# A change to a kernel

A Trainium2 kernel in Tile. Each change is traced through the code before it is run; then its result is given, and at the end why.

## The inputs

From the reference program:

~~~python
D_MODEL = 1024
BATCH = 1
SEQ = 1024
DEPTH = 2
DEC_BATCH = 1
DEC_SEQ = 32
PAST_LEN = 1024
CHUNK = 64
PLE_DIM = 256
N_MIXERS = 2
N_SSD = (DEPTH + 1) // 2
N_MLA = DEPTH // 2
EPS = 1e-6
SSD_D_INNER = 2 * D_MODEL
SSD_HEAD_DIM = 64
SSD_HEADS = SSD_D_INNER // SSD_HEAD_DIM
SSD_GROUPS = 8
SSD_HPG = SSD_HEADS // SSD_GROUPS
SSD_STATE = 128
SSD_CONV_W = 4
SSD_CONV_DIM = SSD_D_INNER + 2 * SSD_GROUPS * SSD_STATE
SSD_IN = SSD_D_INNER + SSD_CONV_DIM + SSD_HEADS
SSD_CHUNK = CHUNK
MLA_HEADS = 16
MLA_NOPE = 64
MLA_ROPE = 32
MLA_V = 64
MLA_Q_LORA = 384
MLA_KV_LORA = 256
MLA_QK = MLA_NOPE + MLA_ROPE
MLA_WIDTH = MLA_HEADS * MLA_V
MLA_IN = MLA_Q_LORA + MLA_KV_LORA + MLA_ROPE + MLA_WIDTH
ROPE_BASE = 10000.0
Q_BLOCK = 128
kernel_name = "hybrid_ssd_mla_streaming_step"
F32 = jnp.float32
~~~

The reference program's inputs, by name, type and shape:

~~~text
x_prompt: float32 [1, 1024, 1024]
x_sample: float32 [1, 32, 1024]
cache_conv: float32 [1, 1, 3, 4096]
state_ssm: float32 [1, 1, 32, 64, 128]
cache_kv_latent: float32 [1, 1, 1024, 256]
cache_k_rope: float32 [1, 1, 1024, 32]
p_prompt: float32 [2, 1, 1024, 256]
p_sample: float32 [2, 1, 32, 256]
ln_w: float32 [2, 1024]
ssd_in_w: float32 [1, 1024, 6176]
ssd_conv_w: float32 [1, 4, 4096]
ssd_conv_b: float32 [1, 4096]
ssd_dt_bias: float32 [1, 32]
ssd_A_log: float32 [1, 32]
ssd_D: float32 [1, 32]
ssd_norm_w: float32 [1, 2048]
ssd_out_w: float32 [1, 2048, 1024]
mla_in_w: float32 [1, 1024, 1696]
mla_q_a_norm: float32 [1, 384]
mla_q_b_w: float32 [1, 384, 1536]
mla_kv_a_norm: float32 [1, 256]
mla_kv_b_w: float32 [1, 256, 2048]
mla_q_nope_norm: float32 [1, 64]
mla_q_rope_norm: float32 [1, 32]
mla_k_nope_norm: float32 [1, 64]
mla_k_rope_norm: float32 [1, 32]
mla_out_w: float32 [1, 1024, 1024]
ple_up_w: float32 [2, 256, 1024]
ple_norm_w: float32 [2, 1024]
ple_gate_w: float32 [2, 1024, 1024]
~~~

## The kernel

This version passes the check below. Parts that the changes do not touch are left out, as marked.

~~~python
import math
from contextlib import ExitStack
import numpy as np
import concourse.bass as bass
import concourse.tile as tile
from concourse import mybir
F32 = mybir.dt.float32
F32R = mybir.dt.float32r
AF = mybir.ActivationFunctionType
ALU = mybir.AluOpType
AX = mybir.AxisListType
EPS = 1e-6
BIG = 2.0 ** 100
P = 128
T1 = 1060
RAWB = 6
TILES1 = [(0, 384), (384, 384), (768, 292)]
SMP1 = 1028
T = 1056
HB = [(0, 528), (528, 528)]
SCALE = 96.0 ** -0.5
def _pv_layout():
    off, table = 0, {}
    for name, n in (
        ("lnw0", 8), ("lnw1", 8), ("plen0", 8), ("plen1", 8), ("cw", 128), ("cb", 32),
        ("cache", 96), ("D", 16), ("snw", 16), ("qan", 3), ("kvan", 2), ("qn", 1), ("qr", 1),
        ("qrs", 1), ("kn", 1), ("krn", 1), ("krs", 1), ("dtb", 1), ("alog", 1),
    ):
        table[name] = (off, n)
        off += n
    return table, off
PV, NPV = _pv_layout()
def layout(inp):
    f = lambda a: np.ascontiguousarray(np.asarray(a), dtype=np.float32)
    g = {k: np.asarray(v) for k, v in inp.items()}
    A = {}
# ... lines 37 to 41 left out
    cols = []
# ... lines 43 to 47 left out
    def put(name, a):
        o, n = PV[name]
        a = np.asarray(a)
        pv[: a.shape[0], o : o + n] = a.reshape(a.shape[0], n)
# ... lines 52 to 66 left out
    put("qn", np.tile(g["mla_q_nope_norm"][0], 2)[:, None])
    put("kn", np.tile(g["mla_k_nope_norm"][0], 2)[:, None])
    swap = lambda v: np.concatenate([v[16:], v[:16]])
    put("qr", np.tile(g["mla_q_rope_norm"][0], 4)[:, None])
    put("qrs", np.tile(swap(g["mla_q_rope_norm"][0]), 4)[:, None])
# ... lines 72 to 87 left out
    qh = qb.reshape(3, P, 16, 96)
# ... lines 89 to 98 left out
    A["wq32"] = f(np.tile(wq[None], (32, 1)))
# ... lines 100 to 103 left out
    bd = np.zeros((3, P, P), np.float32)
    bd[0] = np.kron(np.eye(2), np.ones((64, 64)))
    bd[1] = np.kron(np.eye(4), np.ones((32, 32)))
# ... lines 107 to 112 left out
    A["cosT"] = f(np.tile(cT, (4, 1)))
    A["sinT"] = f(np.tile(sT, (4, 1)))
# ... lines 115 to 128 left out
OUTS = {
# ... lines 130 to 137 left out
def bc_last(ap, n):
    return ap.unsqueeze(len(ap.shape)).to_broadcast(list(ap.shape) + [n])
def bc_mid(ap, n):
    return ap.unsqueeze(1).to_broadcast([ap.shape[0], n, ap.shape[1]])
def rsqrt(nc, c, out, ps, scale, eps):
    nc.scalar.activation(out, ps, AF.Ln, bias=eps, scale=scale)
    nc.scalar.activation(out, out, AF.Exp, scale=-0.5)
def sigmoid(nc, out, x):
    nc.scalar.activation(out, x, AF.Exp, scale=-1.0)
    nc.vector.tensor_scalar(out, out, 1e30, None, op0=ALU.min)
    nc.scalar.activation(out, out, AF.Ln, bias=1.0)
    nc.scalar.activation(out, out, AF.Exp, scale=-1.0)
def load_weight(c, src, nk, m, scale=None):
    nc = c.nc
    raw = c.wp.tile([P, nk, m], F32, tag="wraw", name="wraw")
    nc.sync.dma_start(raw, src)
    if scale is not None:
        ws = c.wp.tile([P, nk, m], F32, tag="wraw", name="wsc")
        nc.gpsimd.tensor_tensor(ws, raw, bc_last(scale, m), op=ALU.mult)
        raw = ws
    wh = c.wp.tile([P, nk, m], F32R, tag="wh", name="wh")
    wl = c.wp.tile([P, nk, m], F32R, tag="wl", name="wl")
    nc.scalar.activation(wh, raw, AF.Copy)
    nc.gpsimd.tensor_tensor(wl, raw, wh.bitcast(F32), op=ALU.subtract)
    return wh, wl
def gemm(c, ps, w, acts, sl, m=P, first=True, last=True):
    wh, wl = w
    n = len(acts)
    for k, (ah, al) in enumerate(acts):
        a, b = ah[:, sl], al[:, sl]
        for i, (ww, aa) in enumerate(((wh, a), (wh, b), (wl, a))):
            c.nc.tensor.matmul(ps, ww[:, k, :m], aa, start=first and k == 0 and i == 0, stop=last and k == n - 1 and i == 2)
def split(c, h, l, x, eng_h=None, eng_l=None):
    nc = c.nc
    (eng_h or (lambda o, i: nc.scalar.activation(o, i, AF.Copy)))(h, x)
    (eng_l or nc.vector).tensor_tensor(l, x, h.bitcast(F32), op=ALU.subtract)
def pvc(c, name, i=0, n=1, rows=P):
    o, _ = PV[name]
    return c.pv[:rows, o + i : o + i + n]
def phase_ssd(c, ctx):
    nc, tc, I, O = c.nc, c.tc, c.I, c.O
    es = ExitStack()
    hnp = es.enter_context(tc.tile_pool(name="hn", bufs=1))
    hn = []
    mm = es.enter_context(tc.tile_pool(name="ps_mm", bufs=3, space=bass.MemoryType.PSUM))
    pt = es.enter_context(tc.tile_pool(name="ps_tr", bufs=2, space=bass.MemoryType.PSUM))
    py = es.enter_context(tc.tile_pool(name="ps_y", bufs=1, space=bass.MemoryType.PSUM))
    pst = es.enter_context(tc.tile_pool(name="ps_st", bufs=1, space=bass.MemoryType.PSUM))
    pn = es.enter_context(tc.tile_pool(name="ps_n", bufs=1, space=bass.MemoryType.PSUM))
    for j in range(3):
        hh, hl = [], []
        for k in range(8):
            hh.append(hnp.tile([P, TILES1[j][1]], F32R, tag=f"hh{j}", name=f"hh{j}_{k}", bufs=8))
            hl.append(hnp.tile([P, TILES1[j][1]], F32R, tag=f"hl{j}", name=f"hl{j}_{k}", bufs=8))
        hn.append((hh, hl))
    with tc.tile_pool(name="xin", bufs=2) as xp:
        for j, (o, n) in enumerate(TILES1):
            xt = xp.tile([P, 8, n], F32, tag="xt", name=f"xt{j}")
            for q in range(4):
                nc.sync.dma_start(xt[:, 2 * q : 2 * q + 2, :], I["xT"][:, 2 * q : 2 * q + 2, o : o + n])
            sq = xp.tile([P, 8, n], F32, tag="sq", name=f"sq{j}", bufs=1)
            nc.scalar.activation(sq[:, 0:4], xt[:, 0:4], AF.Square)
            nc.scalar.activation(sq[:, 4:8], xt[:, 4:8], AF.Square)
            ss = xp.tile([P, n], F32, tag="ss", name=f"ss{j}")
            nc.vector.tensor_reduce(ss, sq.rearrange("p k n -> p n k"), axis=AX.X, op=ALU.add)
            ps = pn.tile([P, 512], F32, tag="n", name=f"psn{j}")
            nc.tensor.matmul(ps[:, :n], c.ones, ss, start=True, stop=True)
            r = xp.tile([P, n], F32, tag="r", name=f"r{j}")
            rsqrt(nc, c, r, ps[:, :n], 1.0 / 1024, c.eps)
            for k in range(8):
                hf = xp.tile([P, n], F32, tag="hf", name=f"hf{j}_{k}")
# ... lines 209 to 212 left out
    def mblock(wsrc, m, evac):
        w = load_weight(c, wsrc, 8, m)
        for j, (o, n) in enumerate(TILES1):
            ps = mm.tile([P, 512], F32, tag="mm", name="mm")
            acts = list(zip(hn[j][0], hn[j][1]))
            gemm(c, ps[:m, :n], w, acts, slice(0, n), m)
            evac(j, o, n, ps[:m, :n])
    kp = es.enter_context(tc.tile_pool(name="keep", bufs=1))
    tokT = kp.tile([P, 9, 96], F32, name="tokT")
    cd_all = kp.tile([P, 32, 9], F32, name="cd_all")
    conv_c = kp.tile([P, 32, 2, 3], F32, name="conv_c")
    if c.ngroups < 8:
        nc.gpsimd.memset(conv_c, 0.0)
    acs_d = c.dp.tile([32, T1], F32, name="acs_d")
    ea_d = c.dp.tile([32, T1], F32, name="ea_d")
    cd_d = c.dp.tile([32, 9], F32, name="cd_d")
    with tc.tile_pool(name="dt", bufs=1) as dp:
        def t(name):
            return dp.tile([32, T1], F32, name=name, tag=name)
# ... lines 232 to 246 left out
        stk = dp.tile([96, T1], F32, name="stk", tag="stk")
        dtv = stk[0:32]
        nc.vector.scalar_tensor_tensor(dtv, pp, 2.0, xr, op0=ALU.mult, op1=ALU.add)
        aneg = dp.tile([32, 1], F32, name="aneg", tag="aneg")
# ... lines 251 to 262 left out
        cdt = dp.tile([32, 9], F32, name="cdt", tag="cdt")
# ... lines 264 to 277 left out
        for ch in range(9):
            o, L = (ch * 128, 128) if ch < 8 else (SMP1, 32)
            ps = pn.tile([P, 512], F32, tag="n", name="pstk")
            nc.tensor.transpose(ps[:L, :96], stk[:, o : o + L], c.ident[:96, :96])
            nc.vector.tensor_copy(tokT[:L, ch], ps[:L, :96])
    wk = es.enter_context(tc.tile_pool(name="work", bufs=1))
    def raw_block(wsrc):
        raw = kp.tile([P, 3 + T1], F32, tag="raw", name="raw", bufs=RAWB)
        def ev(j, o, n, ps):
            nc.scalar.activation(raw[:, 3 + o : 3 + o + n], ps, AF.Copy)
        mblock(wsrc, P, ev)
        return raw
    def conv_block(wsrc, b):
# ... lines 291 to 295 left out
        xh = kp.tile([P, T1], F32, tag="cx", name="cx", bufs=6)
# ... lines 297 to 303 left out
    def gate(g, b, S):
        z = raw_block(I["inW"][6 * g + 4 + b])[:, 3:]
        th = kp.tile([P, 3 + T1], F32, tag="raw", name="zs", bufs=RAWB)[:, 3:]
        sigmoid(nc, th, z)
        nc.gpsimd.tensor_tensor(z, th, z, op=ALU.mult)
        for j, (o, n) in enumerate(TILES1):
            yb = S["y"][j][:, b, :n]
            nc.gpsimd.tensor_tensor(yb, yb, z[:, o : o + n], op=ALU.mult)
    def scan_group(g, S):
        hT = None
        ys = S["y"] = []
        for j in range(3):
            y = wk.tile([P, 2, 384], F32, tag="y", name=f"y{j}", bufs=6)
            ys.append(y)
        nc.gpsimd.memset(ys[2][:, :, 256:260], 0.0)
        for ch in range(9):
# ... lines 320 to 323 left out
            if ch == 8:
                nc.scalar.dma_start(O["ssm_o"][0][:, 256 * g : 256 * g + 256], hT)
                hT = wk.tile([P, 256], F32, tag="hT", name="hT0", bufs=3)
                nc.sync.dma_start(hT, I["h0T"][:, 256 * g : 256 * g + 256])
            ab = wk.tile([P, 4, 128], F32, tag="ab", name="ab", bufs=2)
            nc.sync.dma_start(ab[:L, :, :L], acs_d[4 * g : 4 * g + 4, cs].partition_broadcast(L))
            eb = wk.tile([P, 2, 128], F32, tag="eb", name="eb", bufs=2)
            for hf in range(2):
                nc.sync.dma_start(eb[64 * hf : 64 * hf + 64, :, :L], ea_d[4 * g + hf : 4 * g + 4 : 2, cs].partition_broadcast(64))
            tr = pt.tile([P, 512], F32, tag="tr", name="tr")
# ... lines 334 to 338 left out
            xd = wk.tile([P, 256], F32, tag="xd", name="xd", bufs=2)
            xe = wk.tile([P, 256], F32, tag="xe", name="xe", bufs=2)
            bt = wk.tile([P, 128], F32, tag="bt", name="bt", bufs=2)
            cbm = wk.tile([P, 128], F32, tag="cbm", name="cbm", bufs=2)
# ... lines 343 to 347 left out
            dm = wk.tile([P, 4, 128], F32, tag="dm", name="dm", bufs=2)
            for h in range(4):
                nc.vector.tensor_scalar(dm[:L, h, :L], ab[:L, h, :L], tokT[:L, ch, 32 + 4 * g + h : 33 + 4 * g + h], 0.0, op0=ALU.subtract, op1=ALU.min)
            ex = wk.tile([P, 4, 128], F32, tag="ex", name="ex", bufs=2)
            nc.scalar.activation(ex[:L, :, :L], dm[:L, :, :L], AF.Exp)
            nc.vector.tensor_tensor(ex[:L, :, :L], ex[:L, :, :L], bc_mid(cbm[:L, :L], 4), op=ALU.mult)
            yp = py.tile([P, 2, 2, 128], F32, tag="y", name="yp")
# ... lines 355 to 360 left out
            st = pst.tile([P, 512], F32, tag="st", name="st")
            nc.tensor.matmul(st[:, :256], bt[:L], xe[:L], start=True, stop=True)
            hN = wk.tile([P, 256], F32, tag="hT", name="hT", bufs=3)
            if hT is None:
                nc.vector.tensor_copy(hN, st[:, :256])
            else:
                hm = wk.tile([P, 256], F32, tag="hm", name="hm")
# ... lines 368 to 373 left out
            else:
                t1 = wk.tile([P, 2, 128], F32, tag="t1", name="t1")
# ... lines 376 to 384 left out
    def finish(g, S, j):
        o, n = TILES1[j]
        y = S["y"][j]
        sq = wk.tile([P, 2, 384], F32, tag="sq", name="ysq")
        nc.scalar.activation(sq[:, :, :n], y[:, :, :n], AF.Square)
        ss = wk.tile([P, 384], F32, tag="yss", name="yss")
        nc.gpsimd.tensor_tensor(ss[:, :n], sq[:, 0, :n], sq[:, 1, :n], op=ALU.add)
        ps = pn.tile([P, 512], F32, tag="n", name="psy")
        nc.tensor.matmul(ps[:, :n], c.ones, ss[:, :n], start=True, stop=True)
        r = wk.tile([P, 384], F32, tag="yr", name="yr")
# ... lines 395 to 403 left out
    def bc_blocks(g):
        Ss[g]["B"] = conv_block(I["inW"][6 * g], 16 + g)
        Ss[g]["C"] = conv_block(I["inW"][6 * g + 1], 24 + g)
    def x_block(g, b):
        Ss[g].setdefault("x", []).append(conv_block(I["inW"][6 * g + 2 + b], 2 * g + b))
    G = c.ngroups
# ... lines 410 to 434 left out
def pair(ap, n=264):
    return ap.rearrange("p (a n) -> p a n", a=2)
def mm2(c, name):
    return c.ps.tile([P, 2, 512], F32, tag="mm2", name=name, bufs=3)
def gemm2(c, ps, w, acts, kofs=0, nk=None, m=P, first=True, last=True):
    for a in range(2):
        gemm(c, ps[:m, a, :264], w, acts, slice(264 * a, 264 * a + 264), m, first, last)
def sumsq(c, pool, x, acc, first, wt=None):
    nc = c.nc
    if first:
        nc.scalar.activation(acc, x, AF.Square)
    else:
        sq = wt("sq") if wt else pool.tile([P, 528], F32, tag="sq", name="sq", bufs=2)
        nc.scalar.activation(sq, x, AF.Square)
        nc.gpsimd.tensor_tensor(acc, acc, sq, op=ALU.add)
def norm_r(c, pool, acc, n, tag):
    nc = c.nc
    ps = c.ps.tile([P, 2, 512], F32, tag="n2", name="n2", bufs=1)
    for a in range(2):
        nc.tensor.matmul(ps[:, a, :264], c.ones, acc[:, 264 * a : 264 * a + 264], start=True, stop=True)
    r = pool.tile([P, 528], F32, tag=tag, name=tag, bufs=2)
    rsqrt(nc, c, pair(r), ps[:, :, :264], 1.0 / n, c.eps)
    return r
def phase_out(c, src_d, W, nkb, res, hpool, tmp, ypool, half_done):
    nc = c.nc
    hs, rs = [], []
    for hf, (o, n) in enumerate(HB):
        acts = []
        for k in range(nkb):
            raw = ypool.tile([P, 528], F32, tag="yraw", name="yraw", bufs=3)
            nc.sync.dma_start(raw, src_d[k][:, o : o + n])
            yh = ypool.tile([P, 528], F32R, tag="yh", name="yh", bufs=c.ybufs)
            yl = ypool.tile([P, 528], F32R, tag="yl", name="yl", bufs=c.ybufs)
# ... lines 468 to 470 left out
        acc = tmp.tile([P, 528], F32, tag="acc", name="acc", bufs=2)
        for m in range(8):
# ... lines 473 to 476 left out
            xr = ypool.tile([P, 528], F32, tag="xres", name="xres", bufs=2)
            nc.sync.dma_start(xr, res[m][:, o : o + n])
            h = ypool.tile([P, 528], F32, tag="hf", name="hf", bufs=2)
            nc.vector.tensor_tensor(pair(h), ps[:, :, :264], pair(xr), op=ALU.add)
            hh = hpool.tile([P, 528], F32R, tag="hH", name="hH", bufs=16)
            hl = hpool.tile([P, 528], F32R, tag="hL", name="hL", bufs=16)
# ... lines 483 to 488 left out
def phase_ple(c, i, hs, rs, tmp, ppool, emit):
    nc, I = c.nc, c.I
    pact = []
    for hf, (o, n) in enumerate(HB):
        row = []
        for k in range(2):
            raw = ppool.tile([P, 528], F32, tag="praw", name="praw", bufs=1)
            nc.sync.dma_start(raw, I[f"pT{i}"][:, k, o : o + n])
            ph = ppool.tile([P, 528], F32R, tag="pH", name="pH", bufs=4)
            pl = ppool.tile([P, 528], F32R, tag="pL", name="pL", bufs=4)
# ... lines 499 to 501 left out
    for m in range(8):
        wu = load_weight(c, I[f"upW{i}"][m], 2, P)
        wg = load_weight(c, I[f"gateW{i}"][m], 8, P, scale=pvc(c, f"plen{i}", 0, 8))
        for hf in range(2):
            pu = mm2(c, "pu")
            gemm2(c, pu, wu, pact[hf])
            u = ppool.tile([P, 528], F32, tag="u", name="u", bufs=3)
# ... lines 509 to 511 left out
            t1 = ppool.tile([P, 528], F32, tag="t1", name="t1", bufs=2)
# ... lines 513 to 515 left out
            hr = ppool.tile([P, 528], F32, tag="hr", name="hr", bufs=1)
# ... lines 517 to 520 left out
def phase_mla_in(c, h1s, r1, tmp, st):
    nc, tc, I, O = c.nc, c.tc, c.I, c.O
    def wt(name):
        return tmp.tile([P, 528], F32, tag="w", name=name, bufs=12)
    def mblock(wsrc, m, evac):
        w = load_weight(c, wsrc, 8, m, scale=pvc(c, "lnw1", 0, 8))
        for hf in range(2):
            ps = mm2(c, "psi")
            gemm2(c, ps, w, h1s[hf], m=m)
            evac(hf, ps[:m, :, :264])
    def latent(nblk, wofs, n, wname, done):
        raws = [[None] * nblk for _ in range(2)]
        accs = [None, None]
        for b in range(nblk):
            def ev(hf, ps, b=b):
                raw = wt("lraw")
                nc.vector.tensor_tensor(pair(raw), ps, pair(r1[hf]), op=ALU.mult)
                if b == 0:
                    accs[hf] = tmp.tile([P, 528], F32, tag="acc", name="acc", bufs=2)
                sumsq(c, tmp, raw, accs[hf], b == 0, wt)
                raws[hf][b] = raw
            mblock(I["miW"][wofs + b], P, ev)
        for hf in range(2):
            r = norm_r(c, tmp, accs[hf], n, "rl")
            for b in range(nblk):
                raw = raws[hf][b]
                nc.vector.scalar_tensor_tensor(raw, raw, pvc(c, wname, b), r, op0=ALU.mult, op1=ALU.mult)
                done(b, hf, raw)
    def split_to(pairs, cols, x, xs):
        h, l = pairs
        hv, lv = h[:, cols], l[:, cols]
        nc.scalar.activation(hv, x[:, xs], AF.Copy)
        nc.vector.tensor_tensor(lv, x[:, xs], hv.bitcast(F32), op=ALU.subtract)
    def kv_done(b, hf, x):
        o = 528 * hf
        nc.sync.dma_start(O["lat_o"][b, :, o : o + 528], x)
        n = 528 if hf == 0 else 496
        split_to(st.latp[b], slice(o, o + n), x, slice(0, n))
        if hf == 1:
            split_to(st.lats[b], slice(1024, 1056), x, slice(496, 528))
            nc.gpsimd.tensor_copy(st.latn[:, b], x[:, 496:528])
    latent(2, 0, 256, "kvan", kv_done)
    def ev_kr(hf, ps):
        cs = slice(528 * hf, 528 * hf + 528)
        kraw, kswp, ksq, krr = (wt(n)[:32] for n in ("kraw", "kswp", "ksq", "krr"))
        cosk, sink = wt("cosk")[:32], wt("sink")[:32]
# ... lines 567 to 570 left out
        pn = c.ps.tile([P, 2, 512], F32, tag="n2", name="n2", bufs=1)
        for a in range(2):
            nc.tensor.matmul(pn[:32, a, :264], c.bd32[:32, :32], ksq[:, 264 * a : 264 * a + 264], start=True, stop=True)
        rsqrt(nc, c, pair(krr), pn[:32, :, :264], 1.0 / 32, c.eps[:32])
        nc.sync.dma_start(kswp[0:16], kraw[16:32])
        nc.sync.dma_start(kswp[16:32], kraw[0:16])
        nc.vector.scalar_tensor_tensor(cosk, kraw, pvc(c, "krn", rows=32), cosk, op0=ALU.mult, op1=ALU.mult)
        nc.vector.scalar_tensor_tensor(sink, kswp, pvc(c, "krs", rows=32), sink, op0=ALU.mult, op1=ALU.mult)
        nc.vector.tensor_tensor(cosk, cosk, sink, op=ALU.add)
        nc.vector.tensor_tensor(cosk, cosk, krr, op=ALU.mult)
        nc.sync.dma_start(O["kr_o"][:, cs], cosk)
        nc.sync.dma_start(c.kr_d[0][:, cs], cosk)
    mblock(I["krW"], 32, ev_kr)
    latent(3, 2, 384, "qan", lambda b, hf, x: split_to(st.qan[b], slice(528 * hf, 528 * hf + 528), x, slice(0, 528)))
    for b in range(8):
        def ev(hf, ps, b=b):
            gh = wt("gh")
            nc.vector.tensor_tensor(pair(gh), ps, pair(r1[hf]), op=ALU.mult)
            th = wt("gt")
            sigmoid(nc, th, gh)
            nc.vector.tensor_tensor(gh, th, gh, op=ALU.mult)
            nc.sync.dma_start(c.sg_d[b][:, 528 * hf : 528 * hf + 528], gh)
        mblock(I["miW"][5 + b], P, ev)
def head_sq(c, ps, n):
    sq = c.pre.tile([P, 512], F32, tag="hsq", name="hsq", bufs=2)
    c.nc.scalar.activation(sq[:, :n], ps, AF.Square)
    return sq
def head_norm(c, ps, sq, w, n, bd, tag="mm", x=None):
    nc = c.nc
    pn = c.ps.tile([P, 512], F32, tag=tag, name="hn", bufs=2)
    nc.tensor.matmul(pn[:, :n], bd[0], sq[:, :n], start=True, stop=True)
    r = c.pre.tile([P, 512], F32, tag="hr_", name="hr_", bufs=2)
    rsqrt(nc, c, r[:, :n], pn[:, :n], 1.0 / bd[1], c.eps)
    if x is None:
        x = c.pre.tile([P, 512], F32, tag="hx", name="hx", bufs=4)
    nc.vector.scalar_tensor_tensor(x[:, :n], ps, w, r[:, :n], op0=ALU.mult, op1=ALU.mult)
    return x
def parts(par):
    return slice(64 * par, 64 * par + 64)
def rope_rows(par, i=0):
    o = 32 * i + (64 if par == 0 else 0)
    return slice(o, o + 32)
def gap_rows(par, i=0):
    return rope_rows(par, 1 - i)
KEYB = 4
def phase_sample(c, st, tail):
    nc, tc, I, O = c.nc, c.tc, c.I, c.O
    es = ExitStack()
    sp = es.enter_context(tc.tile_pool(name="smp", bufs=1, reuse_waits="tile"))
    NA = 352
    turn = [0]
    def bank(name):
        turn[0] ^= 1
        return c.ps.tile([P, 512], F32, tag=("mm", "s1")[turn[0]], name=name, bufs=2)
    units, kt = [], {}
    def key_gemm(p, a):
        if a == 0:
            kt[p] = (
                sp.tile([P, T], F32R, tag="kh", name=f"skh{p}", bufs=KEYB),
                sp.tile([P, T], F32R, tag="kl", name=f"skl{p}", bufs=KEYB),
                load_weight(c, I["kW"][p], 2, P),
            )
        ps = bank("psk")
        gemm(c, ps[:, :NA], kt[p][2], st.lats, slice(NA * a, NA * a + NA))
        units.append((p, a, ps, head_sq(c, ps[:, :NA], NA)))
    def key_norm():
        p, a, ps, sq = units.pop(0)
        cols = slice(NA * a, NA * a + NA)
        turn[0] ^= 1
        x = head_norm(c, ps[:, :NA], sq, pvc(c, "kn"), NA, (c.bd64, 64), ("mm", "s1")[turn[0]])[:, :NA]
        h, l = kt[p][0], kt[p][1]
        nc.scalar.activation(h[:, cols], x, AF.Copy)
        nc.vector.tensor_tensor(l[:, cols], x, h[:, cols].bitcast(F32), op=ALU.subtract)
    todo = [(p, a) for p in range(8) for a in range(3)]
    def unit():
        if todo:
            key_gemm(*todo.pop(0))
        if len(units) > 1 or (units and not todo):
            key_norm()
    krn = sp.tile([96, T], F32, tag="t3", name="krs_")
    krs = sp.tile([96, T], F32R, name="krst")
# ... lines 652 to 654 left out
    latt = sp.tile([P, 9, 256], F32, name="latt")
    nc.sync.dma_start(latt[:, 0:8], I["latt"])
    unit()
    unit()
    nc.scalar.activation(krs, krn, AF.Copy)
    nc.vector.tensor_tensor(krs[64:96], krn[64:96], krs[64:96].bitcast(F32), op=ALU.subtract)
    qs = sp.tile([32, 16, 96], F32, tag="t1", name="qs")
    qsf = qs.rearrange("p h d -> p (h d)")
    sl = slice(1024, 1056)
    for v in range(6):
        w = load_weight(c, I["qbN"][v], 3, 256)
        ps = bank("psq")
        for k in range(3):
            ah, al = st.qan[k]
            for i, (a, w_) in enumerate(((ah, w[0]), (al, w[0]), (ah, w[1]))):
                nc.tensor.matmul(ps[:32, :256], a[:, sl], w_[:, k], start=k == 0 and i == 0, stop=k == 2 and i == 2)
        nc.scalar.activation(qsf[:, 256 * v : 256 * v + 256], ps[:32, :256], AF.Copy)
        unit()
    sq = sp.tile([32, 16, 96], F32, tag="t2", name="sqq")
    nc.scalar.activation(sq, qs, AF.Square)
    rr = sp.tile([32, 2, 16], F32, name="rr")
    nc.vector.tensor_reduce(rr[:, 0], sq[:, :, 0:64], axis=AX.X, op=ALU.add)
    nc.vector.tensor_reduce(rr[:, 1], sq[:, :, 64:96], axis=AX.X, op=ALU.add)
    rsqrt(nc, c, rr[:, 0], rr[:, 0], 1.0 / 64, c.eps[:32])
    rsqrt(nc, c, rr[:, 1], rr[:, 1], 1.0 / 32, c.eps[:32])
    wq = sp.tile([32, 96], F32, name="wq")
    nc.sync.dma_start(wq, I["wq32"])
    cs = sp.tile([32, 64], F32, name="cs")
# ... lines 683 to 685 left out
    t = sp.tile([32, 16, 32], F32, name="qt")
# ... lines 687 to 689 left out
    q3 = sp.tile([32, 16, 3, 32], F32, tag="t2", name="q3")
    for i in range(3):
        nc.vector.tensor_tensor(q3[:, :, i], qs[:, :, 64:96], t, op=ALU.add)
    qn = sp.tile([32, 16, 64], F32, tag="t3", name="qn")
# ... lines 694 to 697 left out
    qrt = sp.tile([96, 512], F32R, name="qrt")
    pq = bank("pq")
    for h in range(16):
        nc.tensor.transpose(pq[:96, 32 * h : 32 * h + 32], q3[:, h].rearrange("p a d -> p (a d)"), c.ident[:32, :32])
    nc.scalar.activation(qrt, pq[:96], AF.Copy)
    nc.vector.tensor_tensor(qrt[32:64], pq[32:64], qrt[32:64].bitcast(F32), op=ALU.subtract)
    qnt = [[sp.tile([P, 4, 64 * b + 64], F32R, name=f"qnt{b}{i}") for i in range(2)] for b in range(2)]
    for b in range(2):
        for q_ in qnt[b]:
            nc.gpsimd.memset(q_.bitcast(F32), 0.0)
    pq2 = bank("pq2")
    for p in range(8):
        nc.tensor.transpose(pq2[:, 32 * p : 32 * p + 32], qn[:, 2 * p : 2 * p + 2].rearrange("p a d -> p (a d)"), c.ident[:32, :32])
    pqv = pq2[:, :256].rearrange("p (a q) -> p a q", q=32)
    for par in range(2):
# ... lines 713 to 722 left out
    def scores(g):
        pss = [c.ps.tile([P, 512], F32, tag=t, name="pss", bufs=2)[:, :NA] for t in ("o", "o", "st")]
        mx = sp.tile([P, 12], F32, tag="mx", name="mx", bufs=2)
        pp = sp.tile([P, 3, NA], F32, tag="t2", name="pp")
# ... lines 727 to 743 left out
    def output(g, pp, mx):
        ppf = pp.rearrange("p a n -> p (a n)")
        pt = sp.tile([P, 9, 128], F32, tag="t1", name="pt")
        wv = sp.tile([P, 2, 256], F32, tag="wv", name="wv", bufs=2)
        nc.sync.dma_start(wv, I["vW"][g])
        sg = sp.tile([P, 2, 32], F32, tag="sgs", name="sgs", bufs=2)
        for b in range(2):
            nc.sync.dma_start(sg[:, b], c.sg_d[2 * g + b][:, 1024:1056])
        for q0, nt in ((0, 4), (4, 4), (8, 1)):
            L = 128 if nt == 4 else 32
# ... lines 754 to 756 left out
            if q0 == 4:
                nc.vector.tensor_copy(pt[:L, q0 : q0 + nt], ptp[:L, :nt])
            else:
                nc.scalar.activation(pt[:L, q0 : q0 + nt], ptp[:L, :nt], AF.Copy)
        yield
        po = bank("po")
        for t in range(9):
            L = 128 if t < 8 else 32
            nc.tensor.matmul(po[:, :256], pt[:L, t], latt[:L, t], start=t == 0, stop=t == 8)
        un = sp.tile([P, 256], F32, tag="un", name="un")
        nc.vector.tensor_scalar(un, po[:, :256], mx, None, op0=ALU.mult)
        yield
        pu = bank("pu")
        for b in range(2):
            nc.tensor.transpose(pu[:, 128 * b : 128 * b + 128], un[:, 128 * b : 128 * b + 128], c.ident)
        ut = sp.tile([P, 256], F32, tag="ut", name="ut")
        nc.scalar.activation(ut, pu[:, :256], AF.Copy)
        yield
        pz = bank("pz")
        for b in range(2):
            for k in range(2):
                nc.tensor.matmul(pz[:, 64 * b : 64 * b + 64], wv[:, k, 128 * b : 128 * b + 128],
                                 ut[:, 128 * k + 64 * b : 128 * k + 64 * b + 64], start=k == 0, stop=k == 1)
        os_ = sp.tile([P, 2, 32], F32, tag="os", name="os", bufs=2)
        pzv = pz[:, :128].rearrange("p (b q) -> p b q", b=2)
        for par in range(2):
# ... lines 783 to 786 left out
    for g in range(4):
        pp, mx = scores(g)
        out = output(g, pp, mx)
        for _ in range(2):
            unit()
        if g == 3:
            tail()
        for _ in out:
            unit()
        unit()
    es.close()
ST_PIECES = [
# ... lines 799 to 801 left out
H_ACT = (1, 4, 7, 10)
L_ENG = ("vector", "gpsimd")
V32 = (0, 3, 7)
class Prompt:
    def __init__(self, c, st):
        self.c, self.st, self.x = c, st, {}
    def rope_block(self, g):
        c, nc, I = self.c, self.c.nc, self.c.I
        w = load_weight(c, I["qrW"][g], 3, P)
        fq = c.pre.tile([P, 1024], F32, tag="ropf", name="ropf")
        sw = c.pre.tile([P, 1024], F32, tag="rops", name="rops")
        for a in range(2):
            cols = slice(512 * a, 512 * a + 512)
            ps = c.ps.tile([P, 512], F32, tag="mm", name="psr", bufs=2)
            gemm(c, ps, w, self.st.qan, cols)
            x = head_norm(c, ps, head_sq(c, ps, 512), pvc(c, "qr"), 512, (c.bd32, 32), x=fq[:, cols])
            for h in range(4):
                lo, hi = slice(32 * h, 32 * h + 16), slice(32 * h + 16, 32 * h + 32)
                nc.sync.dma_start(sw[lo, cols], x[hi])
                nc.sync.dma_start(sw[hi, cols], x[lo])
            wc = c.pre.tile([P, 512], F32, tag="wcos", name="wcos")
            ws = c.pre.tile([P, 512], F32, tag="wsin", name="wsin")
            nc.sync.dma_start(wc, I["cosT"][:, cols])
            nc.sync.dma_start(ws, I["sinT"][:, cols])
            nc.vector.tensor_tensor(x, x, wc, op=ALU.mult)
            nc.vector.tensor_tensor(sw[:, cols], sw[:, cols], ws, op=ALU.mult)
            nc.vector.tensor_tensor(fq[:, cols], fq[:, cols], sw[:, cols], op=ALU.add)
        self.rope = fq
    def prep(self, p):
        c, I = self.c, self.c.I
        self.x[p] = out = []
        for wsrc, nk, acts, wn in ((I["qnW"][p], 3, self.st.qan, "qn"), (I["kW"][p], 2, self.st.latp, "kn")):
            w = load_weight(c, wsrc, nk, P)
            for a in range(2):
                ps = c.ps.tile([P, 512], F32, tag="mm", name="psqk", bufs=2)
                gemm(c, ps, w, acts, slice(512 * a, 512 * a + 512))
                out.append(head_norm(c, ps, head_sq(c, ps, 512), pvc(c, wn), 512, (c.bd64, 64)))
def phase_prompt(c, st, pr):
    nc, tc, I, O = c.nc, c.tc, c.I, c.O
    es = ExitStack()
    ap_ = es.enter_context(tc.tile_pool(name="att", bufs=1, reuse_waits="tile"))
    krt = ap_.tile([P, 1024], F32, tag="op", name="krt")
    for q in range(4):
        nc.sync.dma_start(krt[32 * q : 32 * q + 32], c.kr_d[0][:, :1024])
    bufs = []
    def operands(i):
        qk = {}
        for nm in ("qh", "ql", "kh", "kl"):
            qk[nm] = [ap_.tile([P, 1024], F32R, name=f"{nm}{i}{par}") for par in range(2)]
        for par in range(2):
            gp, rw = gap_rows(par, i), rope_rows(par, i)
            nc.gpsimd.dma_start(qk["qh"][par][gp], I["qka"][0])
            nc.gpsimd.dma_start(qk["kh"][par][gp], I["qka"][1])
            nc.gpsimd.memset(qk["ql"][par][gp].bitcast(F32), 0.0)
            nc.gpsimd.memset(qk["kl"][par][gp].bitcast(F32), 0.0)
            nc.scalar.activation(qk["kh"][par][rw], krt[rw], AF.Copy)
            nc.vector.tensor_tensor(qk["kl"][par][rw], krt[rw], qk["kh"][par][rw].bitcast(F32), op=ALU.subtract)
        bufs.append(qk)
    def fill(p):
        i, x = p % 2, pr.x.pop(p)
        qk = bufs[i]
        for par in range(2):
            r, rw = parts(par), rope_rows(par, i)
            eng = L_ENG[par]
            eng = getattr(nc, eng)
            for a in range(4):
                dst = qk[("qh", "kh")[a // 2]][par][r, 512 * (a % 2) : 512 * (a % 2) + 512]
                nc.scalar.activation(dst, x[a][r], AF.Copy)
            nc.scalar.activation(qk["qh"][par][rw], pr.rope[rw], AF.Copy)
            for a in range(4):
                cols = slice(512 * (a % 2), 512 * (a % 2) + 512)
                h, l = qk[("qh", "kh")[a // 2]][par][r, cols], qk[("ql", "kl")[a // 2]][par][r, cols]
                eng.tensor_tensor(l, x[a][r], h.bitcast(F32), op=ALU.subtract)
            nc.vector.tensor_tensor(qk["ql"][par][rw], pr.rope[rw], qk["qh"][par][rw].bitcast(F32), op=ALU.subtract)
    def values(g):
        out = []
        wv = load_weight(c, I["vW"][g], 2, 256)
        for t in range(8):
            ps = c.ps.tile([P, 512], F32, tag="mm", name="psv", bufs=2)
            ts_ = slice(128 * t, 128 * t + 128)
            for k in range(2):
                ah, al = st.latp[k]
                for i, (a, w) in enumerate(((ah, wv[0]), (al, wv[0]), (ah, wv[1]))):
                    nc.tensor.matmul(ps[:, :256], a[:, ts_], w[:, k], start=k == 0 and i == 0, stop=k == 1 and i == 2)
            pv_ = ps[:, :256].rearrange("p (a b d) -> p a b d", a=2, b=2)
            if t in V32:
                vf = ap_.tile([P, 2, 3, 64], F32, tag="vf", name="vf", bufs=len(V32))
                nc.gpsimd.memset(vf[:, :, 1], 1.0)
                nc.scalar.activation(vf[:, :, 0::2], pv_, AF.Copy)
                out.append((vf,))
                continue
            vh = ap_.tile([P, 2, 3, 64], F32R, tag="vh", name="vh", bufs=8 - len(V32))
            vl = ap_.tile([P, 2, 3, 64], F32R, tag="vl", name="vl", bufs=8 - len(V32))
            nc.gpsimd.memset(vh[:, :, 1].bitcast(F32), 1.0)
            nc.gpsimd.memset(vl[:, :, 1].bitcast(F32), 0.0)
            vd = vh[:, :, 0::2]
            nc.scalar.activation(vd, pv_, AF.Copy)
            nc.vector.tensor_tensor(vl[:, :, 0::2], pv_, vd.bitcast(F32), op=ALU.subtract)
            out.append((vh, vl))
        return out
    def row_max(i, par):
        qk = bufs[i]
        qh, ql, kh, kl = (qk[n][par] for n in ("qh", "ql", "kh", "kl"))
        mrow = gap_rows(par, i).start + 10
        mx = ap_.tile([P, 16], F32, tag="mx", name="mx", bufs=2)
        for b in range(8):
            n = max(256, 128 * (b + 1))
            ng, w = (1, n) if n <= 512 else (2, n // 2)
            for a in range(ng):
                ps = c.ps.tile([P, 512], F32, tag="s1", name="s1", bufs=2)
                nc.tensor.matmul(ps[:, :w], qh[:, 128 * b : 128 * b + 128], kh[:, a * w : a * w + w], start=True, stop=True)
                col = b if b < 4 else 2 * b + a
                nc.vector.tensor_reduce(mx[:, col : col + 1], ps[:, : (w if b else 128)], axis=AX.X, op=ALU.max)
        nc.vector.tensor_reduce(mx[:, 4:8], mx[:, 8:16].rearrange("p (a b) -> p a b", b=2), axis=AX.X, op=ALU.max)
        pm = c.ps.tile([P, 512], F32, tag="mm", name="pm", bufs=2)
        nc.tensor.transpose(pm[:8, :128], mx[:, 0:8], c.ident)
        mr = ap_.tile([8, 128], F32R, tag="mr", name="mr", bufs=2)
        nc.scalar.activation(mr, pm[:8, :128], AF.Copy, scale=-1.0)
        nc.gpsimd.dma_start(ql[mrow : mrow + 1, :], mr)
    def head(vt, i, par, opair):
        qk = bufs[i]
        qh, ql, kh, kl = (qk[n][par] for n in ("qh", "ql", "kh", "kl"))
        po = [c.ps.tile([P, 512], F32, tag="o", name="o", bufs=2) for _ in range(2)]
        for idx, (j, q0, n) in enumerate(ST_PIECES):
            ps = c.ps.tile([P, 512], F32, tag="st", name="st", bufs=2)
# ... lines 927 to 930 left out
            pf = ap_.tile([P, 512], F32, tag="pf", name="pf", bufs=3)
            if j not in V32:
                ph = ap_.tile([P, 512], F32R, tag="ph", name="ph", bufs=3)
                pl = ap_.tile([P, 512], F32R, tag="pl", name="pl", bufs=2)
            lo = max(q0, 128 * j) - q0 if j in V32 else 0
            nc.scalar.activation(pf[:, lo:n], ps[:, lo:n], AF.Exp, scale=SCALE)
            bank = q0 // 512
            ob = po[bank][:, q0 + lo - 512 * bank : q0 - 512 * bank + n]
            first = j == 0
            last = (bank == 0 and j == 3) or (bank == 1 and j == 7)
            vs = [v[:, i].rearrange("p a d -> p (a d)") for v in vt[j]]
            l1 = vs[0][:, 64 * par : 64 * par + 128]
            if j in V32:
                nc.tensor.matmul(ob, l1, pf[:, lo:n], start=first, stop=last, skip_group_check=True)
                continue
            if idx in H_ACT:
                nc.scalar.activation(ph[:, :n], pf[:, :n], AF.Copy)
            else:
                nc.vector.tensor_copy(ph[:, :n], pf[:, :n])
            nc.vector.tensor_tensor(pl[:, :n], pf[:, :n], ph[:, :n].bitcast(F32), op=ALU.subtract)
            l2, m2 = (vs[1][:, 0:64], 64) if par == 0 else (vs[1][:, 64:192], 128)
            nc.tensor.matmul(ob, l1, ph[:, :n], start=first, stop=False, skip_group_check=True)
            nc.tensor.matmul(ob, l1, pl[:, :n], start=False, stop=False, skip_group_check=True)
            nc.tensor.matmul(ob[:m2], l2, ph[:, :n], start=False, stop=last, skip_group_check=True)
        p, sp_ = parts(par), parts(1 - par)
        for a in range(2):
            rec = ap_.tile([P, 512], F32, tag="rec", name="rec")
            nc.scalar.activation(rec[p], po[a][sp_], AF.Ln)
            nc.scalar.activation(rec[p], rec[p], AF.Exp, scale=-1.0)
            nc.vector.tensor_tensor(opair[p, 512 * a : 512 * a + 512], po[a][p], rec[p], op=ALU.mult)
# ... lines 961 to 963 left out
    operands(1)
    vt = values(0)
    row_max(0, 1)
    pr.prep(1)
    for p in range(8):
        g, i = p // 2, p % 2
        if p < 7:
            fill(p + 1)
            row_max(1 - i, 0)
        if p < 6:
            pr.prep(p + 2)
            if i == 0:
                pr.rope_block(g + 1)
        opair = ap_.tile([P, 1024], F32, tag="op", name="op")
        sg = ap_.tile([P, 1024], F32, tag="sg", name="sg")
        nc.sync.dma_start(sg, c.sg_d[p][:, :1024])
# ... lines 980 to 982 left out
        head(vt, i, 1, opair)
        if i == 1 and p < 7:
            vt = values(g + 1)
        for a in range(2):
            cols = slice(512 * a, 512 * a + 512)
            nc.gpsimd.tensor_tensor(opair[:, cols], opair[:, cols], sg[:, cols], op=ALU.mult)
        nc.sync.dma_start(c.o_d[p][:, :1024], opair)
    es.close()
def build(tc, nc, I, O, dbg=None, ngroups=8, upto=9):
    c = Ctx()
    c.tc, c.nc, c.I, c.O, c.ngroups = tc, nc, I, O, ngroups
    dbg = dbg or {}
    ctx = ExitStack()
    with ctx:
        cp = ctx.enter_context(tc.tile_pool(name="const", bufs=1))
        c.wp = ctx.enter_context(tc.tile_pool(name="wts", bufs=2))
        c.dp = ctx.enter_context(tc.tile_pool(name="dscr", bufs=1, space=bass.MemoryType.DRAM))
        def scratch(name, shape):
            return [c.dp.tile(shape[1:], F32, name=f"{name}{i}") for i in range(shape[0])]
# ... lines 1002 to 1006 left out
        c.pv = cp.tile([P, NPV], F32, name="pv")
        nc.sync.dma_start(c.pv, I["pv"])
        cst = cp.tile([P, 3, P], F32, name="cst")
        nc.sync.dma_start(cst, I["cst"])
        c.ident, c.ones, c.tri = cst[:, 0], cst[:, 1], cst[:, 2]
        bd = cp.tile([P, 2, P], F32, name="bd")
        nc.sync.dma_start(bd, I["bd"])
        c.bd64, c.bd32 = bd[:, 0], bd[:, 1]
        c.eps = cp.tile([P, 1], F32, name="eps")
# ... lines 1016 to 1021 left out
        def stop():
            for e in reversed(opened):
                e.close()
        def pool(name, side="left", **kw):
            e = ExitStack()
            opened.append(e)
            return e.enter_context(tc.tile_pool(name=name, bufs=1, side=side, reuse_waits="tile", **kw)), e
        c.ps, ps_es = pool("psA", space=bass.MemoryType.PSUM)
        hp, hp_es = pool("hp", "right")
        tmp, tmp_es = pool("tmpA")
        yp, yp_es = pool("yp")
        c.ybufs = 16
        hs, rs = phase_out(c, c.y_d, I["outW"], 16, I["xres"], hp, tmp, yp, None)
        yp_es.close()
        h1p, h1_es = pool("h1p")
        pp, pp_es = pool("pp")
        h1s = [[None] * 8 for _ in range(2)]
        accs = [None, None]
        def emit0(m, hf, h1):
            nc.sync.dma_start(c.h1_d[m][:, 528 * hf : 528 * hf + 528], h1)
            hh = h1p.tile([P, 528], F32R, tag="hH", name="h1H", bufs=16)
            hl = h1p.tile([P, 528], F32R, tag="hL", name="h1L", bufs=16)
            split(c, hh, hl, h1)
            h1s[hf][m] = (hh, hl)
            if m == 0:
                accs[hf] = tmp.tile([P, 528], F32, tag="acc", name="acc1", bufs=2)
            sumsq(c, tmp, h1, accs[hf], m == 0)
        phase_ple(c, 0, hs, rs, tmp, pp, emit0)
        if upto < 3:
            return stop()
        pp_es.close()
        hp_es.close()
        mp, mp_es = pool("mp", "right")
        st = Ctx()
        st.qan = [(mp.tile([P, T], F32R, name=f"qanH{k}"), mp.tile([P, T], F32R, name=f"qanL{k}")) for k in range(3)]
        st.latp = [(mp.tile([P, 1024], F32R, name=f"lpH{k}"), mp.tile([P, 1024], F32R, name=f"lpL{k}")) for k in range(2)]
        sp_, sp_es = pool("lats", "right")
        st.lats = [(sp_.tile([P, T], F32R, name=f"lsH{k}"), sp_.tile([P, T], F32R, name=f"lsL{k}")) for k in range(2)]
        st.latn = sp_.tile([P, 2, 32], F32, name="latn")
        mt, mt_es = pool("mt", "right")
        r1 = [norm_r(c, mt, accs[hf], 1024, "r1") for hf in range(2)]
        for k in range(2):
            for a in range(2):
                raw = mt.tile([P, 528], F32, tag="w", name="lc", bufs=12)[:, :512]
                nc.sync.dma_start(raw, I["latc"][:, k, 512 * a : 512 * a + 512])
                cols = slice(512 * a, 512 * a + 512)
                split(c, st.lats[k][0][:, cols], st.lats[k][1][:, cols], raw)
        phase_mla_in(c, h1s, r1, mt, st)
        mt_es.close()
        h1_es.close()
        tmp_es.close()
        ps_es.close()
        c.ps, ps_es = pool("psB", space=bass.MemoryType.PSUM)
        c.pre, pre_es = pool("pre")
        pr = Prompt(c, st)
        def tail():
            pr.prep(0)
            pr.rope_block(0)
        phase_sample(c, st, tail)
        sp_es.close()
        phase_prompt(c, st, pr)
        pre_es.close()
        mp_es.close()
        ps_es.close()
        if upto < 4:
            return stop()
        c.ps, ps_es = pool("psD", space=bass.MemoryType.PSUM)
        hp, hp_es = pool("hp2", "right")
        tmp, tmp_es = pool("tmpD")
        yp, yp_es = pool("op")
        c.ybufs = 16
        hs, rs = phase_out(c, c.o_d, I["oW"], 8, c.h1_d, hp, tmp, yp, None)
        yp_es.close()
        pp, pp_es = pool("pp2")
        phase_ple(c, 1, hs, rs, tmp, pp, lambda m, hf, h1: nc.sync.dma_start(
            O["y_o"][m, :, 528 * hf : 528 * hf + 528], h1))
        pp_es.close()
# ... lines 1099 to 1101 left out
def kernel(**inputs):
    import concourse.bacc as _bacc
    from concourse.bass_utils import run_bass_kernel_spmd as _run
    nc = _bacc.Bacc("TRN2", target_bir_lowering=False, num_devices=1)
    arrays = {f"in_{k}": v for k, v in layout(inputs).items()}
    I = {k[3:]: nc.dram_tensor(k, v.shape, mybir.dt.from_np(v.dtype), kind="ExternalInput").ap() for k, v in arrays.items()}
    O = {k: nc.dram_tensor(f"out_{k}", s, F32, kind="ExternalOutput").ap() for k, s in OUTS.items()}
# ... lines 1109 to 1123 left out
~~~

## The check

Each version is built for the chip and then run in the instruction-level simulator with its race detector on. The run must end, and the outputs must be finite and agree with the reference within bounds. A version can fail by a data race, a semaphore race, a deadlock, NaN or inf, wrong values, a read of memory that it has not written, or a refusal by the build. The simulator fills memory that was never written with NaN and refuses most reads of bytes that still belong to an earlier tile. Tile gives a tile its slot at its first write; tiles of one tag take their slots in the order in which the code first writes them, while other ready work may be reordered; a deadlock over slots is found when the kernel is built. The race detector takes semaphore waits and drains, with what follows from them, as order. Queue order serves between TensorE's matmuls and transposes, except in the row-tile case below; on another engine it does not order a compute instruction's write after an earlier compute instruction's read, whatever the distance. It also counts as data races, when nothing orders them, two engines on one PSUM bank and 32-partition quadrant, reads included; two matmuls from different row tiles of one tiling mode into one bank and quadrant; and two Pool instructions in which different Q7 cores both read or both write the same 16 partitions, the cores being counted from each operand's start partition. A wait on an engine's compute instruction covers its earlier compute instructions. Most reads of SBUF or PSUM bytes last written under another tensor's name are refused, padding included.

## Change 1, to the kernel above

~~~diff
--- before.py
+++ after.py
@@ -1,3 +1,4 @@
+import itertools
 import math
 from contextlib import ExitStack
 import numpy as np
@@ -581,7 +582,11 @@
         nc.sync.dma_start(O["kr_o"][:, cs], cosk)
         nc.sync.dma_start(c.kr_d[0][:, cs], cosk)
     mblock(I["krW"], 32, ev_kr)
-    latent(3, 2, 384, "qan", lambda b, hf, x: split_to(st.qan[b], slice(528 * hf, 528 * hf + 528), x, slice(0, 528)))
+    def qa_done(b, hf, x):
+        split_to(st.qan[b], slice(528 * hf, 528 * hf + 528), x, slice(0, 528))
+        if hf == 1:
+            nc.gpsimd.tensor_copy(st.qanf[:, b], x[:, 496:528])
+    latent(3, 2, 384, "qan", qa_done)
     for b in range(8):
         def ev(hf, ps, b=b):
             gh = wt("gh")
@@ -613,7 +618,7 @@
 def gap_rows(par, i=0):
     return rope_rows(par, 1 - i)
 KEYB = 4
-def phase_sample(c, st, tail):
+def phase_sample(c, st, ahead):
     nc, tc, I, O = c.nc, c.tc, c.I, c.O
     es = ExitStack()
     sp = es.enter_context(tc.tile_pool(name="smp", bufs=1, reuse_waits="tile"))
@@ -637,7 +642,8 @@
         p, a, ps, sq = units.pop(0)
         cols = slice(NA * a, NA * a + NA)
         turn[0] ^= 1
-        x = head_norm(c, ps[:, :NA], sq, pvc(c, "kn"), NA, (c.bd64, 64), ("mm", "s1")[turn[0]])[:, :NA]
+        x = sp.tile([P, NA], F32, tag="hx", name="hx", bufs=2)
+        head_norm(c, ps[:, :NA], sq, pvc(c, "kn"), NA, (c.bd64, 64), ("mm", "s1")[turn[0]], x)
         h, l = kt[p][0], kt[p][1]
         nc.scalar.activation(h[:, cols], x, AF.Copy)
         nc.vector.tensor_tensor(l[:, cols], x, h[:, cols].bitcast(F32), op=ALU.subtract)
@@ -660,16 +666,15 @@
     nc.vector.tensor_tensor(krs[64:96], krn[64:96], krs[64:96].bitcast(F32), op=ALU.subtract)
     qs = sp.tile([32, 16, 96], F32, tag="t1", name="qs")
     qsf = qs.rearrange("p h d -> p (h d)")
-    sl = slice(1024, 1056)
     for v in range(6):
-        w = load_weight(c, I["qbN"][v], 3, 256)
+        w = sp.tile([P, 3, 256], F32, tag="qw", name="qw", bufs=2)
+        nc.sync.dma_start(w, I["qbN"][v])
         ps = bank("psq")
         for k in range(3):
-            ah, al = st.qan[k]
-            for i, (a, w_) in enumerate(((ah, w[0]), (al, w[0]), (ah, w[1]))):
-                nc.tensor.matmul(ps[:32, :256], a[:, sl], w_[:, k], start=k == 0 and i == 0, stop=k == 2 and i == 2)
+            nc.tensor.matmul(ps[:32, :256], st.qanf[:, k], w[:, k], start=k == 0, stop=k == 2)
         nc.scalar.activation(qsf[:, 256 * v : 256 * v + 256], ps[:32, :256], AF.Copy)
         unit()
+        next(ahead, None)
     sq = sp.tile([32, 16, 96], F32, tag="t2", name="sqq")
     nc.scalar.activation(sq, qs, AF.Square)
     rr = sp.tile([32, 2, 16], F32, name="rr")
@@ -790,7 +795,8 @@
         for _ in range(2):
             unit()
         if g == 3:
-            tail()
+            for _ in ahead:
+                pass
         for _ in out:
             unit()
         unit()
@@ -814,19 +820,25 @@
             cols = slice(512 * a, 512 * a + 512)
             ps = c.ps.tile([P, 512], F32, tag="mm", name="psr", bufs=2)
             gemm(c, ps, w, self.st.qan, cols)
-            x = head_norm(c, ps, head_sq(c, ps, 512), pvc(c, "qr"), 512, (c.bd32, 32), x=fq[:, cols])
-            for h in range(4):
-                lo, hi = slice(32 * h, 32 * h + 16), slice(32 * h + 16, 32 * h + 32)
-                nc.sync.dma_start(sw[lo, cols], x[hi])
-                nc.sync.dma_start(sw[hi, cols], x[lo])
+            head_norm(c, ps, head_sq(c, ps, 512), pvc(c, "qr"), 512, (c.bd32, 32), x=fq[:, cols])
+            yield
+        for h in range(4):
+            lo, hi = slice(32 * h, 32 * h + 16), slice(32 * h + 16, 32 * h + 32)
+            nc.sync.dma_start(sw[lo], fq[hi])
+            nc.sync.dma_start(sw[hi], fq[lo])
+        for a in range(2):
+            cols = slice(512 * a, 512 * a + 512)
             wc = c.pre.tile([P, 512], F32, tag="wcos", name="wcos")
             ws = c.pre.tile([P, 512], F32, tag="wsin", name="wsin")
             nc.sync.dma_start(wc, I["cosT"][:, cols])
             nc.sync.dma_start(ws, I["sinT"][:, cols])
-            nc.vector.tensor_tensor(x, x, wc, op=ALU.mult)
+            nc.vector.tensor_tensor(fq[:, cols], fq[:, cols], wc, op=ALU.mult)
             nc.vector.tensor_tensor(sw[:, cols], sw[:, cols], ws, op=ALU.mult)
             nc.vector.tensor_tensor(fq[:, cols], fq[:, cols], sw[:, cols], op=ALU.add)
-        self.rope = fq
+        h, l = sw.bitcast(F32R), fq.bitcast(F32R)
+        nc.scalar.activation(h, fq, AF.Copy)
+        nc.vector.tensor_tensor(l, fq, sw, op=ALU.subtract)
+        self.rope = (h, l)
     def prep(self, p):
         c, I = self.c, self.c.I
         self.x[p] = out = []
@@ -836,6 +848,11 @@
                 ps = c.ps.tile([P, 512], F32, tag="mm", name="psqk", bufs=2)
                 gemm(c, ps, w, acts, slice(512 * a, 512 * a + 512))
                 out.append(head_norm(c, ps, head_sq(c, ps, 512), pvc(c, wn), 512, (c.bd64, 64)))
+                yield
+def run(*gens):
+    for g in gens:
+        for _ in g:
+            pass
 def phase_prompt(c, st, pr):
     nc, tc, I, O = c.nc, c.tc, c.I, c.O
     es = ExitStack()
@@ -852,8 +869,9 @@
             gp, rw = gap_rows(par, i), rope_rows(par, i)
             nc.gpsimd.dma_start(qk["qh"][par][gp], I["qka"][0])
             nc.gpsimd.dma_start(qk["kh"][par][gp], I["qka"][1])
-            nc.gpsimd.memset(qk["ql"][par][gp].bitcast(F32), 0.0)
-            nc.gpsimd.memset(qk["kl"][par][gp].bitcast(F32), 0.0)
+            eng = nc.gpsimd if i else nc.vector
+            eng.memset(qk["ql"][par][gp].bitcast(F32), 0.0)
+            eng.memset(qk["kl"][par][gp].bitcast(F32), 0.0)
             nc.scalar.activation(qk["kh"][par][rw], krt[rw], AF.Copy)
             nc.vector.tensor_tensor(qk["kl"][par][rw], krt[rw], qk["kh"][par][rw].bitcast(F32), op=ALU.subtract)
         bufs.append(qk)
@@ -867,12 +885,12 @@
             for a in range(4):
                 dst = qk[("qh", "kh")[a // 2]][par][r, 512 * (a % 2) : 512 * (a % 2) + 512]
                 nc.scalar.activation(dst, x[a][r], AF.Copy)
-            nc.scalar.activation(qk["qh"][par][rw], pr.rope[rw], AF.Copy)
+            nc.gpsimd.dma_start(qk["qh"][par][rw], pr.rope[0][rw])
+            nc.gpsimd.dma_start(qk["ql"][par][rw], pr.rope[1][rw])
             for a in range(4):
                 cols = slice(512 * (a % 2), 512 * (a % 2) + 512)
                 h, l = qk[("qh", "kh")[a // 2]][par][r, cols], qk[("ql", "kl")[a // 2]][par][r, cols]
                 eng.tensor_tensor(l, x[a][r], h.bitcast(F32), op=ALU.subtract)
-            nc.vector.tensor_tensor(qk["ql"][par][rw], pr.rope[rw], qk["qh"][par][rw].bitcast(F32), op=ALU.subtract)
     def values(g):
         out = []
         wv = load_weight(c, I["vW"][g], 2, 256)
@@ -964,16 +982,16 @@
     operands(1)
     vt = values(0)
     row_max(0, 1)
-    pr.prep(1)
+    run(pr.prep(1))
     for p in range(8):
         g, i = p // 2, p % 2
         if p < 7:
             fill(p + 1)
             row_max(1 - i, 0)
         if p < 6:
-            pr.prep(p + 2)
+            run(pr.prep(p + 2))
             if i == 0:
-                pr.rope_block(g + 1)
+                run(pr.rope_block(g + 1))
         opair = ap_.tile([P, 1024], F32, tag="op", name="op")
         sg = ap_.tile([P, 1024], F32, tag="sg", name="sg")
         nc.sync.dma_start(sg, c.sg_d[p][:, :1024])
@@ -1058,6 +1076,7 @@
         sp_, sp_es = pool("lats", "right")
         st.lats = [(sp_.tile([P, T], F32R, name=f"lsH{k}"), sp_.tile([P, T], F32R, name=f"lsL{k}")) for k in range(2)]
         st.latn = sp_.tile([P, 2, 32], F32, name="latn")
+        st.qanf = sp_.tile([P, 3, 32], F32, name="qanf")
         mt, mt_es = pool("mt", "right")
         r1 = [norm_r(c, mt, accs[hf], 1024, "r1") for hf in range(2)]
         for k in range(2):
@@ -1074,10 +1093,7 @@
         c.ps, ps_es = pool("psB", space=bass.MemoryType.PSUM)
         c.pre, pre_es = pool("pre")
         pr = Prompt(c, st)
-        def tail():
-            pr.prep(0)
-            pr.rope_block(0)
-        phase_sample(c, st, tail)
+        phase_sample(c, st, itertools.chain(pr.prep(0), pr.rope_block(0)))
         sp_es.close()
         phase_prompt(c, st, pr)
         pre_es.close()
~~~

### Trace

1. The diff, hunk by hunk.
- Import of `itertools`.
- `qa_done` replaces the lambda. It keeps `split_to` and adds a Pool copy into `st.qanf[:, b]`.
- `phase_sample` takes a generator `ahead` in place of `tail`.
- `key_norm` writes into a new `sp` tile of tag "hx" with bufs=2, instead of the `c.pre` tag "hx".
- The `qbN` loop loads raw F32 weights into tag "qw" (bufs=2), does one matmul per k, and calls `next(ahead, None)` once per trip.
- At g == 3 the rest of `ahead` is drained.
- `rope_block` becomes a generator, with the swap DMAs whole-width and the high/low split stored in `sw` and `fq`.
- `prep` yields after each half, and `run` drains generators.
- `operands` picks Vector or Pool for its memsets.
- `fill` copies rope rows by Pool-queue DMA.
- `phase_prompt` wraps its calls in `run`.
- `build` adds the tile `st.qanf` and passes `itertools.chain(pr.prep(0), pr.rope_block(0))`.

2. `st.qanf`: who writes it? `latent(3, 2, 384, "qan", qa_done)` calls `done(b, hf, raw)` for b = 0, 1, 2. At hf = 1, `x[:, 496:528]` holds global columns 528 + 496 = 1024 to 1055, the former `sl`. All of [P, 3, 32] is written. The tile lives in pool "lats", closed after `phase_sample`, and its readers are in `phase_sample`. Closed by `if hf == 1:` and the place of `sp_es.close()`.

3. New matmul: `st.qanf[:, k]` is [128, 32] F32 and `w[:, k]` is [128, 256] F32. The output is 32 x 256 fp32, 1 KiB inside one bank. Start is at k == 0 and stop at k == 2, so there is one group. Both operands are F32 in SBUF. The tile `w` is fully written by its DMA. It is legal and its value is the same product without the split.

4. `key_norm`: the call passes tag and `x` positionally, matching `tag="mm", x=None`. `x[:, :n]` with n = 352 covers the tile. Since `prep(0)` holds four "hx" tiles of `c.pre` until `fill(0)`, the separate tag keeps the key units from waiting on them.

5. Does `ahead` fit the PSUM tags while key units are open? `c.ps` tag "mm" has bufs=2 and "s1" has bufs=2. `bank` flips `turn[0]`, where 0 gives "mm" and 1 gives "s1". A `unit()` runs `key_gemm` (one flip), then, if two units are open, `key_norm` of the older (one flip). One unit therefore stays open between calls, its `ps` still to be read by the `scalar_tensor_tensor` in `head_norm`.
- Start, turn 0. First unit: turn 1, K0 in "s1", left open.
- Second unit: turn 0, K1 in "mm"; `key_norm` of K0 flips to 1, its `hn` in "s1". Open: K1 in "mm", turn 1.

6. Trip v = 0.
- `psq`: turn 0, "mm". It is copied out and freed.
- `unit()`: K2 at turn 1, "s1"; `key_norm` of K1 at turn 0, `hn` in "mm". That `hn` takes the slot freed by `psq`. K1 and `hn` are then released. Open: K2 in "s1", turn 0.
- `next(ahead)`: `prep(0)` runs its first half. `psqk` takes one "mm" slot and `head_norm`'s `hn` (default tag "mm") the other. K2 is not in "mm", so this trip is fine.

7. Trip v = 1.
- `psq`: turn 1, "s1".
- `unit()`: K3 at turn 0, "mm"; `key_norm` of K2 at turn 1, `hn` in "s1", in the slot of the freed `psq`. Open: K3 in "mm", turn 1.
- `next(ahead)`: the second half of prep's q block. `psqk` takes the second "mm" slot. Then `pn = c.ps.tile(... tag=tag, name="hn", bufs=2)` needs a third.

8. Can either slot be freed first?
- `psqk` is read last by `nc.vector.scalar_tensor_tensor(x[:, :n], ps, w, r[:, :n], ...)`. That needs `r`, which needs this same `hn`. It cannot free itself.
- K3 is read last in `key_norm` of trip v = 2. There `psq` is at turn 0, "mm"; K4 at turn 1, "s1"; `key_norm` of K3 at turn 0, so its `hn` is again "mm". In first-write order for tag "mm" that `hn` comes after prep's `hn` and after `psq`. K3's last read needs the `r` made from it.
So prep's `hn` waits for K3 or `psqk`. K3 waits for a later "mm" tile, which waits behind prep's `hn`. `psqk` waits for prep's `hn`. The cycle is closed.

9. Does reordering or an unseen line open it? Tiles of one tag are first written in code order, so moving ready work cannot put K3's `hn` ahead. Three lines before `latt` are left out; might an extra `unit()` there shift the parity? After a steady unit the open tile's tag index is always `turn ^ 1`, and a unit leaves `turn` unchanged. Each v trip adds one flip from `psq`, so the open tile is in "mm" on every second trip whatever the start. When the next unit is that of a v trip, its `hn` also takes the same tag as its own `ps`. The six trips call `next(ahead)` four times into `prep(0)`, and two of those meet an open "mm" unit.

10. Was the old `tail()` subject to this? By g == 3 the units called are 2 + 6 + 2 + 3·6 + 2 = 30, with three yields per `output`, against 24 entries of `todo`. `todo` and `units` are empty there, so `prep(0)` had both "mm" slots. The move into the v loop alone creates the overlap.

11. Space: in `sp` "qw" adds 2·3072 = 6144 B and "hx" 2·1408 = 2816 B, and in `lats` `qanf` adds 384 B. Adding the visible tiles at that point:
- `sp` about 90976
- `pre` 28672
- `lats` 17536
- `mp` 41728
- `wts` 24576
- constants near 4000
The total is about 207488 B, against the about 208 KiB that the Trainium skill's page on SBUF leaves usable. Lines left out of the print prevent an exact close, but no overflow is shown.

12. `rope_block`: `sw` rows are all written by eight 16-row DMAs over 1024 columns, after both halves of `fq`. Then `h` overwrites `sw` from `fq`, and `l` overwrites `fq` elementwise with `fq - sw`. The views share their tiles, so the dependencies are tracked. The F32R copies in `fill` keep the dtype, so they do not cast, and rows `rw` match on both sides.

13. `operands`: Vector memsets on 32-row gaps for i = 0 go to SBUF F32 views and are legal. `run` drains the generators in order, so `pr.rope` is set before the next `fill` reads it.

14. Weighing. Values, operands and first writes of the new tiles hold as far as printed. The fault on every schedule is the slot cycle on PSUM tag "mm" in trip v = 1: K3, `psqk` and prep's `hn` need three slots of two. Slots are resolved when the kernel is built, so the forecast is a deadlock reported there, before any simulated value.

Verdict before the run: it deadlocks (chance of passing: 3 in 100).

### Result

The version deadlocked.

~~~text
DeadlockException: Deadlock detected!
Tile wcos_15092 (needed by I-15094, InstDMACopy from kernel.py::833) is waiting for a slot of tag 'wcos' (without tag= or offset=, a tile's tag is its name) of pool 'pre' (bufs=1); all of that tag's slots are held by wcos_15085.
Tile wsin_15093 (needed by I-15095, InstDMACopy from kernel.py::834) is waiting for a slot of tag 'wsin' (without tag= or offset=, a tile's tag is its name) of pool 'pre' (bufs=1); all of that tag's slots are held by wsin_15086.
Tile wv_14985 (needed by I-14986, InstDMACopy from kernel.py::753) is waiting for a slot of tag 'wv' (without tag= or offset=, a tile's tag is its name) of pool 'smp' (bufs=2); all of that tag's slots are held by wv_14569, wv_14777.
Tile sgs_14987 (needed by I-14988, InstDMACopy from kernel.py::756) is waiting for a slot of tag 'sgs' (without tag= or offset=, a tile's tag is its name) of pool 'smp' (bufs=2); all of that tag's slots are held by sgs_14571, sgs_14779.
Tile hsq_14201 (needed by I-14202, InstActivation from kernel.py::601) is waiting for a slot of tag 'hsq' (without tag= or offset=, a tile's tag is its name) of pool 'pre' (bufs=2); all of that tag's slots are held by hsq_14157, hsq_14178.
Tile wh_14286 (needed by I-14288, InstActivation from kernel.py::161) is waiting for a slot of tag 'wh' (without tag= or offset=, a tile's tag is its name) of pool 'wts' (bufs=2); all of that tag's slots are held by wh_14146, wh_14214.
Tile hn_14180 (needed by I-14181, InstMatmult from kernel.py::606) is waiting for a slot of tag 'mm' of pool 'psB' (bufs=2); all of that tag's slots are held by psk_14150, psqk_14168.
Tile qw_14334 (needed by I-14335, InstDMACopy from kernel.py::671) is waiting for a slot of tag 'qw' (without tag= or offset=, a tile's tag is its name) of pool 'smp' (bufs=2); all of that tag's slots are held by qw_14187, qw_14275.
[cut]
~~~

## Trying a fix

Steps 7 and 8 found it: hn_14180 (I-14181, line 606) waits for tag 'mm', whose two slots psk_14150 and psqk_14168 hold. The message is cut; its other waits fit as followers. Prep and rope need another bank for hn; 'st' is idle in the loop, and one default serves both.

~~~diff
--- before.py
+++ after.py
@@ -601,5 +601,5 @@
     c.nc.scalar.activation(sq[:, :n], ps, AF.Square)
     return sq
-def head_norm(c, ps, sq, w, n, bd, tag="mm", x=None):
+def head_norm(c, ps, sq, w, n, bd, tag="st", x=None):
     nc = c.nc
     pn = c.ps.tile([P, 512], F32, tag=tag, name="hn", bufs=2)
~~~

Tag 'mm' then holds at most the open key unit and one psqk or psr, while hn has 'st'. The six next calls cover four prep halves and both rope halves, before any scores. 'hsq' and 'wh' peak at two of two, and no bank is added. In the prompt, hn is released before head uses 'st'. The SBUF total near 207488 B, close to its limit, and numeric paths not yet run remain the risks. Chance of passing: 83 in 100.

The patched version passed the check.

The pass shows that moving `hn` to "st" breaks the cycle for the check; the patched version was not run on a chip. It cures the fault and keeps the interleaving. It gives up separate slots in the prompt phase, where the `hn` of `prep` and `rope_block` now shares two "st" slots with `head`. "at most the open key unit and one psqk or psr" omits that unit's own `hn`, and `psq` before it; with either, the tag still holds two tiles.

## Why change 1 failed

The rule is that tiles of one tag are first written in code order, so when all slots of a tag are held, it deadlocks if no slot can be released until a tile of that tag that still waits for a slot is written. It comes from the check as stated. Before the change `tail()` ran `prep(0)` only after all 24 key units were done, so no open unit held a slot of tag "mm".

On a chip. The build stops while the instructions are being ordered, so no program exists and nothing reaches a chip.

The trace in hindsight. The forecast was right, and steps 7 and 8 decided it. Recounted, the 30 unit calls against 24 entries of `todo` hold.

One reason in step 12 is false: it says that the F32R copies in `fill` keep the dtype and so do not cast. The Trainium skill's page on DMA says that a float32r source is read as float32, so a float32r destination always casts, and that only a DMA issued from GpSimd may cast. The copies are legal because `nc.gpsimd` issues them, and the verdict does not rest on this.

Step 9 counts only the calls into `prep(0)`. The sixth call runs the second half of `rope_block(0)` and meets an open "mm" unit as well; the patched default of `head_norm` covers that place too. Step 11 could not close its total. The patched version keeps `qw`, `qanf` and the rope split, and its pass bears out steps 2 and 3, settles the open total of step 11 and shows the copies of step 12 to be legal, for this check.

To carry over. When work is interleaved into a loop that leaves a tile open between trips, count per tag the open tile plus every tile the inserted work holds at once, and compare the count with `bufs`. If it is larger, check whether any held tile can be released without a later tile of that same tag.
